# A change to a kernel

A Trainium2 kernel in Tile for eight cores. Each change is traced through the code before it is run; then its result is given, and at the end why.

## The inputs

From the reference program:

~~~python
D_MODEL = 1024
BATCH = 1
SEQ = 256
DEPTH = 2
HG_HEADS = 4
HG_DK = 128
HG_DV = 128
HG_WIDTH = HG_HEADS * HG_DV
HG_CHUNK = 64
DA_HEADS = 4
DA_HEAD_DIM = 64
DA_V_DIM = 2 * DA_HEAD_DIM
DA_WIDTH = DA_HEADS * DA_V_DIM
Q_BLOCK = 128
D_FF = 2816
N_EXPERTS = 8
TOP_K = 2
D_FF_EXPERT = 3584
N_DENSE = (DEPTH + 1) // 2
N_MOE = DEPTH // 2
ADA_CHUNKS = 6
EPS = 1e-6
IN_SIZES = (HG_HEADS * HG_DK, HG_HEADS * HG_DK, HG_WIDTH, HG_WIDTH,
            DA_HEADS * 2 * DA_HEAD_DIM, DA_HEADS * 2 * DA_HEAD_DIM, DA_WIDTH,
            D_MODEL, D_MODEL)
D_IN = sum(IN_SIZES)
kernel_name = "hybrid_hgrn2_diffattn_moe_adaln"
_drawn_inputs = setup_float32
def setup_float32(seed: int = 0) -> dict:
    key = jax.random.key(0)
    ks = jax.random.split(key, 24)
    f32 = jnp.float32
    D = D_MODEL
    def nrm(k, shape, scale):
        return jax.random.normal(k, shape, f32) * scale
    def gain(k, shape):
        return 1.0 + 0.05 * jax.random.normal(k, shape, f32)
    return {
        "x": nrm(ks[0], (BATCH, SEQ, D), 1.0),
        "c": nrm(ks[1], (BATCH, D), 1.0),
        "ada_w": nrm(ks[2], (DEPTH, D, ADA_CHUNKS * D), 0.5 * D ** -0.5),
        "ada_b": nrm(ks[3], (DEPTH, ADA_CHUNKS * D), 0.02),
        "norm_mix_g": gain(ks[4], (DEPTH, D)),
        "norm_ffn_g": gain(ks[5], (DEPTH, D)),
        "w_in": nrm(ks[6], (DEPTH, D, D_IN), D ** -0.5),
        "hgrn_lb_logits": nrm(ks[7], (DEPTH, HG_HEADS * HG_DK), 0.5),
        "hgrn_norm_g": gain(ks[8], (DEPTH, HG_DV)),
        "da_qnorm_g": gain(ks[9], (DEPTH, DA_HEAD_DIM)),
        "da_knorm_g": gain(ks[10], (DEPTH, DA_HEAD_DIM)),
        "da_lambda": nrm(ks[11], (DEPTH, 4, DA_HEAD_DIM), 0.1),
        "da_subln_g": gain(ks[12], (DEPTH, DA_V_DIM)),
        "w_branch_a": nrm(ks[13], (DEPTH, HG_WIDTH, D), HG_WIDTH ** -0.5),
        "w_branch_b": nrm(ks[14], (DEPTH, DA_WIDTH, D), DA_WIDTH ** -0.5),
        "w_out": nrm(ks[15], (DEPTH, D, D), D ** -0.5),
        "ffn_w1": nrm(ks[16], (N_DENSE, D, D_FF), D ** -0.5),
        "ffn_w3": nrm(ks[17], (N_DENSE, D, D_FF), D ** -0.5),
        "ffn_w2": nrm(ks[18], (N_DENSE, D_FF, D), D_FF ** -0.5),
        "moe_router": nrm(ks[19], (N_MOE, D, N_EXPERTS), D ** -0.5),
        "moe_w1": nrm(ks[20], (N_MOE, N_EXPERTS, D, D_FF_EXPERT), D ** -0.5),
        "moe_w3": nrm(ks[21], (N_MOE, N_EXPERTS, D, D_FF_EXPERT), D ** -0.5),
        "moe_w2": nrm(ks[22], (N_MOE, N_EXPERTS, D_FF_EXPERT, D), D_FF_EXPERT ** -0.5),
    }
def setup_float32(seed=0):
    import zlib
    import numpy as np
    out = dict(_drawn_inputs(seed))
    spreads = {}
    factors = {'hgrn_norm_g': 4.492,
     'da_qnorm_g': 5.262,
     'da_knorm_g': 4.406,
     'da_lambda': 2.669,
     'da_subln_g': 4.607}
    for name, (base, spread) in spreads.items():
        noise = np.random.default_rng([zlib.crc32(name.encode()), seed]).standard_normal(out[name].shape)
        drawn = base * np.exp(spread * noise) if base else spread * noise
        out[name] = __import__('jax').numpy.asarray(drawn.astype(out[name].dtype))
    for name, factor in factors.items():
        out[name] = (out[name] * factor).astype(out[name].dtype)
    return out
def setup_inputs():
    return {k: jnp.asarray(v).astype(jnp.bfloat16) for k, v in setup_float32(0).items()}
~~~

## The kernel

This version passes the check below. Parts that the changes do not touch are left out, as marked.

~~~python
import math
import numpy as np
import ml_dtypes
import concourse.bass as bass
from concourse import mybir
G8 = [list(range(8))]
BF = mybir.dt.bfloat16
FH = mybir.dt.float16
F32 = mybir.dt.float32
I32 = mybir.dt.int32
A = mybir.ActivationFunctionType
O = mybir.AluOpType
X = mybir.AxisListType.X
CORES = ("core_a", "core_b", "hbm")
# ... lines 15 to 21 stand in the diff
    return {
        "ada_w": (None, None, CORES),
        "ada_b": (None, CORES),
        "hgrn_lb_logits": (None, ("core_b", "hbm")),
        "w_branch_a": (None, None, CORES),
        "w_branch_b": (None, None, CORES),
        "w_out": (None, None, CORES),
# ... lines 29 to 32 left out
        "moe_w1": (None, CORES, None, None),
        "moe_w3": (None, CORES, None, None),
        "moe_w2": (None, CORES, None, None),
    }
def _tables():
    b = np.zeros((128, 704), np.float32)
    b[:, 0:128] = np.eye(128)
    b[0:64, 128:192] = 1.0
    b[64:128, 192:256] = 1.0
    b[:, 256:384] = np.triu(np.ones((128, 128)), 1)
    b[:, 384:512] = np.arange(1, 129)[None, :]
    s = np.arange(128)[:, None] % 32
    t = np.arange(32)[None, :]
    for i, B in enumerate([32, 16, 8, 4, 2]):
        h = B // 2
        b[:, 512 + 32 * i:544 + 32 * i] = (s // B == t // B) & (s % B < h) & (t % B >= h)
    b[:, 672:704] = s == t
    per = np.zeros((8, 128, 8 + 384), np.float32)
    for r in range(8):
        per[r, :, r] = 1.0
        slope = 2.0 ** (-8.0 * (r % 4 + 1) / 4)
        q = np.arange(128)[:, None]
        k = np.arange(256)[None, :]
        d0 = q - k[:, :128]
        d1 = q + 128 - k
        per[r, :, 8:136] = np.where(d0 >= 0, -slope * d0, NEG)
        per[r, :, 136:392] = np.where(d1 >= 0, -slope * d1, NEG)
    return b.astype(ml_dtypes.bfloat16), per.astype(ml_dtypes.bfloat16)
def kernel(tc, ins, outs):
    nc = tc.nc
    V, S, P, T = nc.vector, nc.scalar, nc.gpsimd, nc.tensor
    out = outs[0]
    pid = nc.partition_id()
    cb, cper = _tables()
    tb_b = nc.inline_tensor(cb, name="tabb")
    tb_p = nc.inline_tensor(cper, name="tabp")
    with tc.sbuf_pool(name="cst", bufs=1) as cst, \
# ... lines 70 to 72 left out
        def psum(dt=F32):
            return pp.tile([128, 512 if dt == F32 else 1024], dt, name="psb", tag="psb")
        def after(inst, marker):
            if marker is not None:
                tc.add_manual_dep(inst.ins, marker.ins.name, mybir.DependencyInfo(mybir.DependencyClass.Sync, mybir.DependencyReason.DATA),
                                  reason="weight stream pacing")
        acts, pend = [], []
        def order_only(inst, prev):
            tc.add_manual_dep(inst.ins, prev.ins.name, mybir.DependencyInfo(mybir.DependencyClass.NoSync, mybir.DependencyReason.SCHED_ONLY),
                              reason="activation table order")
        def act(*a, **kw):
            inst = S.activation(*a, **kw)
            for p in pend:
                order_only(inst, p)
            acts.append(inst)
            if len(acts) > 3:
                pend.clear()
            return inst
# ... lines 91 to 106 left out
        def kp(ap):
            return ap.rearrange("(k p) c -> p k c", p=128)
        def view(key, n, c, off=0):
            return ring(key)[:, off:off + n * c].rearrange("p (k c) -> p k c", c=c)
        pieces = []
        def piece(key, off, n, c, src, parts=128):
            pieces.append((key, off, n, c, src, parts))
        def add_ada(l):
            src = kp(ins["ada_w"][l])
            for h in range(2):
                piece(f"ada{l}{h}", 0, 4, 768, src[:, 4 * h:4 * h + 4])
        def add_win(l):
            src = kp(ins["w_in"][l])
            base = (pid % 4) * 128 + (pid // 4) * 2048
            for j in (1, 0, 2, 3):
                piece(f"wA{l}", 1024 * j, 8, 128, src[:, :, bass.ds(base + 512 * j, 128)])
            for j in range(2):
                piece(f"wB{l}", 1024 * j, 8, 128, src[:, :, bass.ds(pid * 128 + 3584 + 1024 * j, 128)])
# ... lines 125 to 131 stand in the diff
        piece("f1", 0, 8, 352, kp(ins["ffn_w1"][0]))
        piece("f3", 0, 8, 352, kp(ins["ffn_w3"][0]))
        piece("f2", 0, 2, 1024, kp(ins["ffn_w2"][0, 0:256]))
        piece("f2", 2048, 1, 1024, ins["ffn_w2"][0, 256:352].unsqueeze(1), 96)
# ... lines 136 to 138 left out
        for c in range(7):
            for nm, w in (("g", "moe_w1"), ("u", "moe_w3")):
# ... lines 141 to 147 left out
        def stream(n, marker=None):
            for _ in range(n):
                if ptr[0] >= len(pieces):
                    return
                key, off, k, c, src, parts = pieces[ptr[0]]
                if key not in ring_tiles and len(order) >= RING and order[len(order) - RING] not in consumed:
                    return
                ptr[0] += 1
                dst = view(key, k, c, off)
                if parts < 128:
# ... lines 158 to 191 stand in the diff
        iota1 = cB[:, 384:512]
        maskt = cB[:, 512:704].rearrange("p (l t) -> p l t", t=32)
        abias = cP[:, 8:392]
        onest = cst.tile([128, 128], BF, name="onest")
        P.memset(onest[:], 1.0)
        ones = onest[:]
        onesf = cst.tile([128, 256], F32, name="onesf")
        P.memset(onesf[:], 1.0)
        epst = cst.tile([128, 1], F32, name="epst")
        V.memset(epst[:], EPS)
        idh = cst.tile([128, 128], FH, name="idh")
# ... lines 203 to 274 stand in the diff
                shb = cst.tile([128, 2, 8], FH, name=f"shb{l}")
                V.tensor_copy(shb[:], fv[:, 0:4:3])
                own_t = cst.tile([128, 5, 8], F32, name=f"ownt{l}")
                oh = onehot[:].unsqueeze(1).broadcast_to([128, 2, 8])
                V.tensor_tensor(own_t[:, 0:2], res[:], oh, O.mult)
                V.tensor_tensor(own_t[:, 2:4], fv[:, 2:6:3], oh, O.mult)
                V.tensor_tensor(own_t[:, 4], fv[:, 3], onehot[:], O.mult)
                own = cst.tile([128, 5], F32, name=f"own{l}")
                V.tensor_reduce(own[:], own_t[:], X, O.add)
                return dict(fv=fv, a=res, shb=shb, own=own)
# ... lines 285 to 297 left out
            for t in range(2):
                T.transpose(ps[:, 128 * t:128 * t + 128], xo[:, t], ident)
            V.tensor_copy(xr[:], ps[:, 0:256])
            hT = xe.tile([128, 8, 256], FH, name="hT")
            for k in range(8):
                if k % 4 == 0:
                    ps = psum(dt=FH)
                pv = ps[:].rearrange("p (k t) -> p k t", k=4)
                for t in range(2):
                    T.transpose(pv[:, k % 4, 128 * t:128 * t + 128], xn[:, t, 128 * k:128 * k + 128], idh[:])
                if k % 2:
# ... lines 309 to 314 stand in the diff
            def bcast_rstd(full, tag):
# ... lines 316 to 326 stand in the diff
            def send_x(a_own):
                pay = wk.tile([128, 130], F32, name="pay", tag="pay")
                V.tensor_scalar(pay[:].bitcast(FH)[:, 0:256], xr[:], a_own, None, O.mult)
                sq = wk.tile([128, 256], BF, name="sqx", tag="sqx")
                act(sq[:], xr[:], A.Square)
                ps = psum()
                for t in range(2):
                    T.matmul(ps[:, t:t + 1], sq[:, 128 * t:128 * t + 128], ones[:, 0:1], start=True, stop=True)
                V.tensor_copy(pay[:, 128:130], ps[:, 0:2])
                return gather("x", pay[:])
            def sigmoid(dst, x, bias=None):
                if bias is None:
                    act(dst, x, A.Exp, scale=-1.0)
                else:
                    act(dst, x, A.Exp, scale=-1.0, bias=bias)
                V.tensor_scalar(dst, dst, 1e18, 1.0, O.min, O.add)
# ... lines 343 to 349 stand in the diff
                if R is not None:
                    psb = psum()
                    for j in range(6):
                        for k in range(8):
                            T.matmul(psb[:, j:j + 1], wcol(j)[:, k], bias_sh[:, k:k + 1], start=k == 0, stop=k == 7)
# ... lines 355 to 390 stand in the diff
                mk = None
                for k in range(4):
                    m = T.matmul(psA[:, 0:256], wpa[:, k], oall[:, k], start=k == 0, stop=k == 3)
                    mk = mk or m
# ... lines 395 to 398 left out
                V.tensor_tensor(ya[:, 0], psA[:, 0:256], sg[:, 0], O.mult)
                V.tensor_tensor(ya[:, 1], psB[:, 0:256], sg[:, 1], O.mult)
# ... lines 401 to 407 stand in the diff
                    m = T.matmul(ps[:, 0:256], wo[:, k], yall[:, k], start=k == 0, stop=k == 7)
                    mk = mk or m
                done(f"wB{l}")
                V.scalar_tensor_tensor(xr[:], ps[:, 0:256], AD[l]["own"][:, 2:3], xr[:], O.mult, O.add)
                yield mk
            def head_norm(wk, o, n, lhsT, gain, dst, tag):
                sq = wk.tile([128, 256], BF, name="hsq", tag="hsq" + tag)
                act(sq[:], o, A.Square)
                ps = psum()
                T.matmul(ps[:, 0:256], lhsT, sq[:], start=True, stop=True)
# ... lines 418 to 529 stand in the diff
                vt = wk.tile([128, 2, 128], FH, name="vt_d")
                V.tensor_copy(vt[:], psv[:, 0:256].rearrange("p (t c) -> p t c", t=2))
# ... lines 532 to 535 left out
                for c in range(2):
                    pr = slice(64 * c, 64 * c + 64)
                    ps = psum()
                    T.matmul(ps[:, 0:128], qn[pr, 0:128], kn[pr, 0:128], start=True, stop=True)
                    T.matmul(ps[:, 128:384], qn[pr, 128:256], kn[pr, :], start=True, stop=True)
                    V.tensor_tensor(sc[:, c], ps[:, 0:384], abias, O.add)
                    for i in range(2):
                        cr = slice(128 * i, 128 + 256 * i)
# ... lines 544 to 547 left out
                V.reciprocal(rl[:], lsum[:])
                V.tensor_scalar(rl[:, 2:4], rl[:, 2:4], nlam[:, l:l + 1], None, O.mult)
                w = wk.tile([128, 384], FH, name="wda")
                for i in range(2):
                    cr = slice(128 * i, 128 + 256 * i)
                    V.tensor_scalar(pe[:, 1, cr], pe[:, 1, cr], rl[:, 2 + i:3 + i], None, O.mult)
                    V.scalar_tensor_tensor(w[:, cr], pe[:, 0, cr], rl[:, i:i + 1], pe[:, 1, cr], O.mult, O.add)
                psw = psum(dt=FH)
                for i in range(3):
# ... lines 557 to 568 stand in the diff
                rs = wk.tile([128, 256], F32, name="hrso")
                rstd_from(rs[:], ps[:, 0:256], 128)
                V.tensor_tensor(op[:], og[:], rs[:], O.mult)
            mx0 = mixer(0, hT, None, None)
            mk = next(mx0)
            stream(9, mk)
            mk = next(mx0)
            xes.__exit__(None, None, None)
            stream(1, mk)
# ... lines 578 to 584 stand in the diff
            psb = psum()
            for i in range(2):
# ... lines 587 to 593 left out
            Rf = bcast_rstd(xa32, "f")
            with tc.sbuf_pool(name="ffp", bufs=1, reuse_waits="tile") as wf:
                table(SET_SILU)
                hid = wf.tile([128, 3, 256], BF, name="hid")
                mk = None
                for j in range(3):
                    c = cw[j]
                    tt = wf.tile([128, 2, 256], F32, name="ftt", tag=f"ftt{j}")
                    for i in range(2):
                        ps = psum()
                        for k in range(8):
                            m = T.matmul(ps[0:c, 0:256], fw(i)[:, k, 128 * j:128 * j + c], xa[:, k, 0:256], start=k == 0, stop=k == 7)
                            mk = mk or m
# ... lines 607 to 614 left out
                for d in range(8):
# ... lines 616 to 621 left out
                    else:
                        act(fo[:, d], ps[:, 0:256], A.Copy)
# ... lines 624 to 626 left out
                fr = gather("f", fo[:], rearrange="R p S f -> S p R f")
            ps = psum()
            mk = None
            for r in range(8):
                m = T.matmul(ps[:, 0:256], ident, fr[:, r], start=r == 0, stop=r == 7)
                mk = mk or m
# ... lines 633 to 639 stand in the diff
            mk = next(mx1)
            stream(1, mk)
            mk = next(mx1)
            stream(1, mk)
            pay = wk.tile([128, 154], F32, name="payr")
            xa2 = wk.tile([128, 256], FH, name="xa2")
            V.tensor_scalar(xa2[:], xr[:], AD1["own"][:, 1:2], None, O.mult)
            sq = wk.tile([128, 256], BF, name="sqx", tag="sqx")
            act(sq[:], xr[:], A.Square)
            shr = wk.tile([128, 128], FH, name="shr")
            V.tensor_copy(shr[:], AD1["own"][:, 4:5].broadcast_to([128, 128]))
            pst = psum(dt=FH)
            for t in range(2):
                T.transpose(pst[:, 128 * t:128 * t + 128], xa2[:, 128 * t:128 * t + 128], idh[:])
            psl = psum()
            T.matmul(psl[:, 18:26], shr[:], rt[:], start=True, stop=True)
            for t in range(2):
                T.matmul(psl[:, 9 * t:9 * t + 8], xa2[:, 128 * t:128 * t + 128], rt[:], start=True, stop=True)
                T.matmul(psl[:, 9 * t + 8:9 * t + 9], sq[:, 128 * t:128 * t + 128], ones[:, 0:1], start=True, stop=True)
# ... lines 659 to 665 stand in the diff
                rv = red[:, 0:18].rearrange("p (t c) -> p t c", c=9)
                rstd = wm.tile([128, 2], F32, name="mrstd")
                rstd_from(rstd[:], rv[:, :, 8], 1024)
                lg = wm.tile([128, 2, 8], F32, name="lg")
                for t in range(2):
                    V.scalar_tensor_tensor(lg[:, t], rv[:, t, 0:8], rstd[:, t:t + 1], red[:, 18:26], O.mult, O.add)
# ... lines 672 to 702 left out
                def select(dst, P_):
                    mk = None
                    for h in range(2):
                        ps = psum()
                        for k in range(4):
                            for t in range(2):
                                m = T.matmul(ps[:, 128 * k:128 * k + 128], rx[:, 4 * h + k, 128 * t:128 * t + 128], P_[:, t], start=t == 0, stop=t == 1)
                                mk = mk or m
# ... lines 711 to 713 left out
                mk = select(hE, Psel)
# ... lines 715 to 767 left out
                for t in range(2):
                    T.transpose(ps[:, 128 * t:128 * t + 128], xr[:, 128 * t:128 * t + 128], cF[:])
                g2r = wm.tile([128, 128], F32, name="g2r")
                V.tensor_copy(g2r[:], AD1["own"][:, 3:4].broadcast_to([128, 128]))
                T.matmul(ps[:, 256:384], g2r[:], cF[:], start=True, stop=True)
                V.tensor_copy(xtok[:], ps[:, 0:384].rearrange("p (a c) -> p a c", a=3))
                ps = psum()
                for r in range(8):
                    T.matmul(ps[:, 0:256], ident, mr[:, r].rearrange("p t c -> p (t c)"), start=r == 0, stop=r == 7)
                zf = wm.tile([128, 2, 128], F32, name="zf")
                zb = wm.tile([128, 2, 128], BF, name="zb")
# ... lines 779 to 785 stand in the diff
        P2 = wo.tile([128, 2, 128], FH, name="P2")
        for t in range(2):
            V.tensor_scalar(P2[:, t], iota1, pm[:, 2 + t:3 + t], rstd[:, t:t + 1], O.is_equal, O.mult)
        h2 = wo.tile([128, 8, 128], FH, name="h2")
# ... lines 790 to 817 left out
~~~

## The check

Each version is built for the chip and then run in the instruction-level simulator with its race detector on. The run must end, and the outputs must be finite and agree with the reference within bounds. A version can fail by a data race, a semaphore race, a deadlock, NaN or inf, wrong values, a read of memory that it has not written, or a refusal by the build. The simulator fills memory that was never written with NaN and refuses most reads of bytes that still belong to an earlier tile. Tile gives a tile its slot at its first write; tiles of one tag take their slots in the order in which the code first writes them, while other ready work may be reordered; a deadlock over slots is found when the kernel is built.

## Change 1, to the kernel above

~~~diff
--- before.py
+++ after.py
@@ -15,7 +15,7 @@
 EPS = 1e-6
 NEG = -1e30
 LV = [256, 128, 64, 32, 16, 8, 4, 2]
-RING = 13
+RING = 15
 SET_LN = "natural_log_exp_and_others"
 SET_SILU = "silu_and_others"
 def input_shard_spec():
@@ -125,7 +125,7 @@
         def add_out(l):
             piece(f"wB{l}", 2048, 4, 128, kp(ins["w_branch_a"][l]))
             piece(f"wB{l}", 2560, 4, 128, kp(ins["w_branch_b"][l]))
-            piece(f"wB{l}", 3072, 8, 128, kp(ins["w_out"][l]))
+            piece(f"wB{l}", 3072, 8, 128, ins["w_out"][l].rearrange("(p k) c -> p k c", k=8))
         add_ada(0)
         add_win(0)
         add_out(0)
@@ -158,34 +158,39 @@
                     dst = dst[0:parts]
                 after(nc.sync.dma_start(out=dst, in_=src), marker)
         table(SET_LN)
+        crow = cst.tile([8, 128], BF, name="crow")
         rows = cst.tile([128, 128], BF, name="rows")
         V.memset(rows[:], 0.0)
         cB = cst.tile([128, 704], BF, name="cB")
         cP = cst.tile([128, 392], BF, name="cP")
-        nc.scalar.dma_start(out=rows[0:8, :], in_=ins["c"][0].rearrange("(k p) -> k p", p=128))
+        nc.sync.dma_start(out=crow[:], in_=ins["c"][0].rearrange("(k p) -> k p", p=128))
         nc.scalar.dma_start(out=cB[:], in_=tb_b[:, :])
-        stream(2)
+        stream(1)
+        R_AB, R_NM, R_NF, R_HG, R_SL, R_LB, R_QN, R_KN, R_LV = 8, 20, 36, 52, 54, 56, 58, 60, 62
+        nc.scalar.dma_start(out=rows[8:20, :], in_=ins["ada_b"].rearrange("l (j p) -> (l j) p", p=128))
+        nc.scalar.dma_start(out=rows[20:36, :], in_=ins["norm_mix_g"].rearrange("l (j p) -> (l j) p", p=128))
+        nc.scalar.dma_start(out=rows[36:52, :], in_=ins["norm_ffn_g"].rearrange("l (j p) -> (l j) p", p=128))
+        stream(1)
         xes = tc.sbuf_pool(name="entry", bufs=1)
         xe = xes.__enter__()
         xt = xe.tile([128, 2, 1024], BF, name="xt")
         nc.sync.dma_start(out=xt[:], in_=ins["x"][0].rearrange("(t p) d -> p t d", p=128))
-        R_AB, R_NM, R_NF, R_HG, R_SL, R_LB, R_QN, R_KN, R_LV = 8, 20, 36, 52, 54, 56, 58, 60, 62
-        nc.scalar.dma_start(out=rows[8:20, :], in_=ins["ada_b"].rearrange("l (j p) -> (l j) p", p=128))
-        nc.scalar.dma_start(out=rows[20:36, :], in_=ins["norm_mix_g"].rearrange("l (j p) -> (l j) p", p=128))
-        nc.scalar.dma_start(out=rows[36:52, :], in_=ins["norm_ffn_g"].rearrange("l (j p) -> (l j) p", p=128))
-        nc.scalar.dma_start(out=rows[52:54, :], in_=ins["hgrn_norm_g"][:, :])
-        nc.scalar.dma_start(out=rows[54:56, :], in_=ins["da_subln_g"][:, :])
-        nc.scalar.dma_start(out=rows[56:58, :], in_=ins["hgrn_lb_logits"][:, :])
-        for hh in range(2):
-            nc.scalar.dma_start(out=rows[58:60, 64 * hh:64 * hh + 64], in_=ins["da_qnorm_g"][:, :])
-            nc.scalar.dma_start(out=rows[60:62, 64 * hh:64 * hh + 64], in_=ins["da_knorm_g"][:, :])
-        nc.scalar.dma_start(out=rows[62:70, 0:64], in_=ins["da_lambda"].rearrange("l a d -> (l a) d"))
+        xo = xe.tile([128, 2, 128], BF, name="xo")
+        nc.scalar.dma_start(out=cP[:], in_=tb_p[bass.ds(pid, 1)].rearrange("o p c -> (o p) c"))
+        stream(4)
+        rows2 = cst.tile([128, 128], BF, name="rows2")
+        P.memset(rows2[:], 0.0)
+        nc.scalar.dma_start(out=rows2[52:54, :], in_=ins["hgrn_norm_g"][:, :])
+        nc.scalar.dma_start(out=rows2[54:56, :], in_=ins["da_subln_g"][:, :])
+        nc.scalar.dma_start(out=rows2[56:58, :], in_=ins["hgrn_lb_logits"][:, :])
+        for R_, nm in ((R_QN, "da_qnorm_g"), (R_KN, "da_knorm_g")):
+            nc.scalar.dma_start(out=rows2[R_:R_ + 2, :].rearrange("l (h d) -> l h d", h=2),
+                                in_=ins[nm][:, :].unsqueeze(1).broadcast_to([2, 2, 64]))
+        nc.scalar.dma_start(out=rows2[62:70, 0:64], in_=ins["da_lambda"].rearrange("l a d -> (l a) d"))
         rt = cst.tile([128, 8], BF, name="rt")
         nc.scalar.dma_start(out=rt[:], in_=ins["moe_router"][0])
-        nc.sync.dma_start(out=cP[:], in_=tb_p[bass.ds(pid, 1)].rearrange("o p c -> (o p) c"))
-        xo = xe.tile([128, 2, 128], BF, name="xo")
+        stream(2)
         nc.sync.dma_start(out=xo[:], in_=ins["x"][0].rearrange("(t p) d -> p t d", p=128)[:, :, bass.ds(pid * 128, 128)])
-        stream(6)
         ident = cB[:, 0:128]
         bones = cB[:, 128:256]
         triu = cB[:, 256:384]
@@ -203,72 +208,57 @@
         V.tensor_copy(idh[:], ident)
         cF = cst.tile([128, 128], F32, name="cF")
         P.tensor_copy(cF[:], ident)
+        vec = cst.tile([128, 128], F32, name="vec")
+        ps = psum(dt=BF)
+        T.transpose(ps[:, 0:8], crow[:], ident[0:8, 0:8])
+        tmp = cst.tile([128, 4, 8], F32, name="cst_tmp")
+        V.tensor_copy(tmp[:, 3], ps[:, 0:8])
+        act(tmp[:, 0], tmp[:, 3], A.Exp, scale=-1.0)
+        V.tensor_scalar(tmp[:, 1], tmp[:, 0], 1e18, 1.0, O.min, O.add)
+        V.reciprocal(tmp[:, 2], tmp[:, 1])
+        cs = cst.tile([128, 8], FH, name="cs")
+        V.tensor_tensor(cs[:], tmp[:, 3], tmp[:, 2], O.mult)
         ps = psum(dt=BF)
         T.transpose(ps[:, 0:128], rows[:], ident)
-        vec = cst.tile([128, 128], F32, name="vec")
-        V.tensor_copy(vec[:], ps[:, 0:128])
-        tmp = cst.tile([128, 4, 8], F32, name="cst_tmp")
-        act(tmp[:, 0], vec[:, 0:8], A.Exp, scale=-1.0)
-        V.tensor_scalar(tmp[:, 1], tmp[:, 0], 1.0, None, O.add)
-        V.reciprocal(tmp[:, 2], tmp[:, 1])
-        cs = cst.tile([128, 8], FH, name="cs")
-        V.tensor_tensor(cs[:], vec[:, 0:8], tmp[:, 2], O.mult)
+        V.tensor_copy(vec[:, 8:52], ps[:, 8:52])
         onehot = cst.tile([128, 8], F32, name="onehot")
         V.tensor_copy(onehot[:], cP[:, 0:8])
-        lvv = vec[:, R_LV:R_LV + 8].rearrange("p (l b) -> p l b", b=2)
-        lamp = cst.tile([128, 4], F32, name="lamp")
-        V.tensor_tensor(lamp[:], lvv[:, :, 0], lvv[:, :, 1], O.mult)
-        lampb = cst.tile([128, 2, 4], BF, name="lampb")
-        V.tensor_copy(lampb[:, 0], lamp[:])
-        V.tensor_tensor(lampb[:, 1], lamp[:], lampb[:, 0], O.subtract)
-        ps = psum()
-        for i in range(2):
-            T.matmul(ps[:, 0:4], ones, lampb[:, i], start=i == 0, stop=i == 1)
-        lams = cst.tile([128, 4], F32, name="lams")
-        act(lams[:], ps[:, 0:4], A.Exp)
-        nlam = cst.tile([128, 2], F32, name="nlam")
-        lam_init = [0.8 - 0.6 * math.exp(-0.3 * l) for l in range(2)]
-        gq = cst.tile([128, 2], F32, name="gq")
-        gsl = cst.tile([128, 2], F32, name="gsl")
-        V.tensor_scalar(gq[:], vec[:, R_QN:R_QN + 2], 0.125, None, O.mult)
-        for l in range(2):
-            V.tensor_tensor(nlam[:, l:l + 1], lams[:, 2 * l + 1:2 * l + 2], lams[:, 2 * l:2 * l + 1], O.subtract)
-            V.tensor_scalar(nlam[:, l:l + 1], nlam[:, l:l + 1], -lam_init[l], None, O.add)
-            V.tensor_scalar(gsl[:, l:l + 1], vec[:, R_SL + l:R_SL + l + 1], 1.0 - lam_init[l], None, O.mult)
-        lb = cst.tile([128, 4], F32, name="lb")
-        V.tensor_tensor(lb[:, 0:1], vec[:, R_LB:R_LB + 1], vec[:, R_LB + 1:R_LB + 2], O.subtract)
-        act(lb[:, 1:2], lb[:, 0:1], A.Exp)
-        V.tensor_scalar(lb[:, 1:2], lb[:, 1:2], 1.0, None, O.add)
-        V.reciprocal(lb[:, 2:3], lb[:, 1:2])
-        V.tensor_scalar(lb[:, 3:4], lb[:, 2:3], -1.0, 1.0, O.mult, O.add)
         agt = {}
         for n, sh, dt in (("ada0", [128, 8, 6], F32), ("ada1", [128, 8, 6], F32), ("o", [128, 8, 256], FH), ("y", [128, 8, 256], FH),
-                          ("x", [128, 8, 130], F32), ("f", [128, 8, 256], BF), ("r", [128, 8, 154], F32),
-                          ("m", [128, 8, 2, 128], BF), ("z", [128, 2, 1024], BF)):
+                          ("x", [128, 8, 154], F32), ("f", [128, 8, 256], BF)):
             agt[n] = wk.tile(sh, dt, name="ag_" + n)
+        agv = {n: agt[n][:] for n in ("ada0", "ada1", "o", "y", "f")}
+        agv["x"] = agt["x"][:, :, 0:130]
+        agv["r"] = agt["x"][:]
+        agv["m"] = agt["f"][:].rearrange("p r (t c) -> p r t c", t=2)
+        agv["z"] = agt["o"][:].bitcast(BF).rearrange("p r f -> p (r f)").rearrange("p (t d) -> p t d", t=2)
         nsem = 13
         with tc.collective(replica_groups=G8, shared_outs=[t[:] for t in agt.values()], sems=nsem) as cc:
             sem_i = [0]
-            def gather(name, src, repeat="R p f -> S p R f", rearrange=None):
+            def gather(name, src, repeat="R p f -> S p R f", rearrange=None, sizes=None):
                 sem = cc.sems[sem_i[0]]
                 sem_i[0] += 1
-                dst = agt[name]
+                dst = agv[name]
                 if rearrange:
-                    inc = cc.remote_dma_broadcast_einops(dst[:], src, remote_sem=sem, rearrange=rearrange)
+                    inc = cc.remote_dma_broadcast_einops(dst, src, remote_sem=sem, rearrange=rearrange)
                 else:
-                    inc = cc.remote_dma_broadcast_einops(dst[:], src, remote_sem=sem, repeat=repeat)
-                cc.wait_inc(sem, inc, acquire=[dst[:]])
+                    inc = cc.remote_dma_broadcast_einops(dst, src, remote_sem=sem, repeat=repeat, sizes=sizes)
+                cc.wait_inc(sem, inc, acquire=[dst])
                 return dst
             def ada_layer(l):
                 ps = psum()
-                for j in range(6):
-                    for k in range(8):
-                        T.matmul(ps[:, j:j + 1], view(f"ada{l}{k // 4}", 4, 768)[:, k % 4, 128 * j:128 * j + 128], cs[:, k:k + 1], start=k == 0, stop=k == 7)
+                for h in range(2):
+                    for j in range(6):
+                        for k in range(4):
+                            T.matmul(ps[:, 6 * h + j:6 * h + j + 1], view(f"ada{l}{h}", 4, 768)[:, k, 128 * j:128 * j + 128],
+                                     cs[:, 4 * h + k:4 * h + k + 1], start=k == 0, stop=k == 3)
                 done(f"ada{l}0", f"ada{l}1")
                 mine = wk.tile([128, 6], F32, name="ada_m", tag=f"ada_m{l}")
-                V.tensor_tensor(mine[:], ps[:, 0:6], vec[:, R_AB + 6 * l:R_AB + 6 * l + 6], O.add)
+                adb = wk.tile([128, 6], F32, name="ada_b", tag=f"ada_b{l}")
+                V.tensor_tensor(adb[:], ps[:, 0:6], vec[:, R_AB + 6 * l:R_AB + 6 * l + 6], O.add)
+                V.tensor_tensor(mine[:], ps[:, 6:12], adb[:], O.add)
                 full = gather(f"ada{l}", mine[:])
-                fv = full[:].rearrange("p r j -> p (r j)").rearrange("p (c k) -> p c k", k=8)
+                fv = full.rearrange("p r j -> p (r j)").rearrange("p (c k) -> p c k", k=8)
                 res = cst.tile([128, 2, 8], F32, name=f"adaA{l}")
                 V.scalar_tensor_tensor(res[:, 0], fv[:, 1], 1.0, vec[:, R_NM + 8 * l:R_NM + 8 * l + 8], O.add, O.mult)
                 V.scalar_tensor_tensor(res[:, 1], fv[:, 4], 1.0, vec[:, R_NF + 8 * l:R_NF + 8 * l + 8], O.add, O.mult)
@@ -309,6 +299,37 @@
                     act(hT[:, k], pv[:, k % 4], A.Identity, scale=AD0["a"][:, 0, k:k + 1], bias=AD0["fv"][:, 0, k:k + 1])
                 else:
                     V.tensor_scalar(hT[:, k], pv[:, k % 4], AD0["a"][:, 0, k:k + 1], AD0["fv"][:, 0, k:k + 1], O.mult, O.add)
+            ps = psum(dt=BF)
+            T.transpose(ps[:, 0:128], rows2[:], ident)
+            V.tensor_copy(vec[:, 52:128], ps[:, 52:128])
+            lvv = vec[:, R_LV:R_LV + 8].rearrange("p (l b) -> p l b", b=2)
+            lamp = cst.tile([128, 4], F32, name="lamp")
+            V.tensor_tensor(lamp[:], lvv[:, :, 0], lvv[:, :, 1], O.mult)
+            lampb = cst.tile([128, 2, 4], BF, name="lampb")
+            V.tensor_copy(lampb[:, 0], lamp[:])
+            V.tensor_tensor(lampb[:, 1], lamp[:], lampb[:, 0], O.subtract)
+            ps = psum()
+            for i in range(2):
+                T.matmul(ps[:, 0:4], ones, lampb[:, i], start=i == 0, stop=i == 1)
+            lams = cst.tile([128, 4], F32, name="lams")
+            act(lams[:], ps[:, 0:4], A.Exp)
+            nlam = cst.tile([128, 2], F32, name="nlam")
+            lam_init = [0.8 - 0.6 * math.exp(-0.3 * l) for l in range(2)]
+            gq = cst.tile([128, 2], F32, name="gq")
+            gsl = cst.tile([128, 2], F32, name="gsl")
+            V.tensor_scalar(gq[:], vec[:, R_QN:R_QN + 2], 0.125, None, O.mult)
+            for l in range(2):
+                V.tensor_tensor(nlam[:, l:l + 1], lams[:, 2 * l + 1:2 * l + 2], lams[:, 2 * l:2 * l + 1], O.subtract)
+                V.tensor_scalar(nlam[:, l:l + 1], nlam[:, l:l + 1], -lam_init[l], None, O.add)
+                V.tensor_scalar(gsl[:, l:l + 1], vec[:, R_SL + l:R_SL + l + 1], 1.0 - lam_init[l], None, O.mult)
+            lb = cst.tile([128, 4], F32, name="lb")
+            V.tensor_tensor(lb[:, 0:1], vec[:, R_LB:R_LB + 1], vec[:, R_LB + 1:R_LB + 2], O.subtract)
+            act(lb[:, 1:2], lb[:, 0:1], A.Exp)
+            V.tensor_scalar(lb[:, 1:2], lb[:, 1:2], 1.0, None, O.add)
+            V.reciprocal(lb[:, 2:3], lb[:, 1:2])
+            V.tensor_scalar(lb[:, 3:4], lb[:, 2:3], -1.0, 1.0, O.mult, O.add)
+            lnp = cst.tile([128, 1], F32, name="lnp")
+            act(lnp[:], lb[:, 3:4], A.Ln)
             def rstd_from(dst, src, n):
                 act(dst, src, A.Ln, scale=1.0 / n, bias=epst[:])
                 return act(dst, dst, A.Exp, scale=-0.5)
@@ -316,11 +337,11 @@
                 tot = wk.tile([128, 2], F32, name="tot", tag="tot" + tag)
                 V.tensor_reduce(tot[:], full[:, :, 128:130].rearrange("p r t -> p t r"), X, O.add)
                 rstd_from(tot[:], tot[:], 1024)
-                rep = wk.tile([128, 2, 128], F32, name="rep", tag="rep")
+                rep = wk.tile([128, 2, 128], FH, name="rep", tag="rep")
                 V.tensor_copy(rep[:], tot[:].unsqueeze(2).broadcast_to([128, 2, 128]))
                 ps = psum()
                 for t in range(2):
-                    T.matmul(ps[:, 128 * t:128 * t + 128], rep[:, t], cF[:], start=True, stop=True)
+                    T.matmul(ps[:, 128 * t:128 * t + 128], rep[:, t], idh[:], start=True, stop=True)
                 R = wk.tile([128, 256], F32, name="R", tag="R")
                 act(R[:], ps[:, 0:256], A.Copy)
                 return R
@@ -343,7 +364,11 @@
                 act(dst, dst, A.Ln)
                 act(dst, dst, A.Exp, scale=-1.0)
             def mixer(l, hsrc, R, bias_sh):
-                pj = wk.tile([128, 6, 256], F32, name="pj", tag="pj")
+                pj = wk.tile([128, 2, 256], F32, name="pj", tag="pj")
+                qk = wk.tile([128, 2, 256], FH, name="qk", tag="qk")
+                vb = wk.tile([128, 256], FH, name="vb", tag="vb")
+                gt = wk.tile([128, 2, 256], F32, name="gt", tag="gt")
+                dst = [qk[:, 1], pj[:, 0], vb[:], pj[:, 1], gt[:, 0], gt[:, 1]]
                 bias = None
                 def wcol(j):
                     return view(f"wA{l}", 8, 128, 1024 * j) if j < 4 else view(f"wB{l}", 8, 128, 1024 * (j - 4))
@@ -355,36 +380,41 @@
                     bias = wk.tile([128, 6], F32, name="pbias")
                     V.tensor_copy(bias[:], psb[:, 0:6])
                     R = R()
-                def block(j):
+                def block_mm(j):
                     ps = psum()
                     first = None
                     for k in range(8):
                         m = T.matmul(ps[:, 0:256], wcol(j)[:, k], hsrc[:, k, 0:256], start=k == 0, stop=k == 7)
                         first = first or m
+                    return ps, first
+                def block_ev(j, ps):
                     if R is None:
-                        act(pj[:, j], ps[:, 0:256], A.Copy)
+                        act(dst[j], ps[:, 0:256], A.Copy)
                     else:
-                        V.tensor_tensor(pj[:, j], ps[:, 0:256], R[:], O.mult)
-                        act(pj[:, j], pj[:, j], A.Identity, bias=bias[:, j:j + 1])
-                    return first
-                mk = block(1)
-                block(0)
-                block(2)
-                block(3)
+                        t = wk.tile([128, 256], F32, name="evt", tag=f"evt{j % 2}")
+                        V.tensor_tensor(t[:], ps[:, 0:256], R[:], O.mult)
+                        act(dst[j], t[:], A.Identity, bias=bias[:, j:j + 1])
+                mk = None
+                for j in (1, 0, 2, 3):
+                    ps, m = block_mm(j)
+                    block_ev(j, ps)
+                    mk = mk or m
                 done(f"wA{l}")
+                ps4 = block_mm(4)[0]
+                ps5 = block_mm(5)[0]
                 op = wk.tile([128, 256], FH, name="op", tag="op")
                 yield mk
                 with tc.If(pid < 4) as cmp:
                     with tc.sbuf_pool(name=f"hgp{l}", bufs=1, reuse_waits="tile") as ph:
-                        hg_body(l, pj, op, ph)
+                        hg_body(l, pj, qk, vb, op, ph)
                 with cmp.Else():
                     with tc.sbuf_pool(name=f"dap{l}", bufs=1, reuse_waits="tile") as ph:
-                        da_body(l, pj, op, ph)
+                        da_body(l, pj, qk, vb, op, ph)
                 oall = gather("o", op[:])
-                block(4)
-                block(5)
+                block_ev(4, ps4)
+                block_ev(5, ps5)
                 sg = wk.tile([128, 2, 256], F32, name="sg", tag="sg")
-                sigmoid(sg[:], pj[:, 4:6])
+                sigmoid(sg[:], gt[:])
                 wpa = view(f"wB{l}", 8, 128, 2048)
                 wo = view(f"wB{l}", 8, 128, 3072)
                 psA = psum()
@@ -401,7 +431,7 @@
                 yb = wk.tile([128, 256], FH, name="yb", tag="yb")
                 V.tensor_tensor(yb[:], ya[:, 0], ya[:, 1], O.add)
                 yield mk
-                yall = gather("y", yb[:])
+                yall = gather("y", yb[:], repeat="R (a b) f -> S (R a) b f", sizes={"b": 8})
                 ps = psum()
                 mk = None
                 for k in range(8):
@@ -418,112 +448,113 @@
                 rs = wk.tile([128, 256], F32, name="hrs", tag="hrs" + tag)
                 rstd_from(rs[:], ps[:, 0:256], n)
                 V.scalar_tensor_tensor(dst, o, gain, rs[:], O.mult, O.mult)
-            def hg_body(l, pj, op, wk):
-                q, z, vi, g = pj[:, 0], pj[:, 1], pj[:, 2], pj[:, 3]
+                return ps
+            def hg_body(l, pj, qk, vb, op, wk):
+                z, g = pj[:, 0], pj[:, 1]
                 a = wk.tile([128, 4, 256], F32, name="hga")
                 na, e, ln, ls = a[:, 0], a[:, 1], a[:, 2], a[:, 3]
                 V.scalar_tensor_tensor(na, z, -1.0, z, O.mult, O.min)
                 act(e, na, A.Exp)
                 act(ln, e, A.Ln, bias=1.0)
                 V.scalar_tensor_tensor(ls, z, 0.0, ln, O.min, O.subtract)
-                kt = wk.tile([128, 256], F32, name="hgk")
+                kd = wk.tile([128, 256], F32, name="hgkd")
                 f = wk.tile([128, 256], F32, name="hgf")
+                b2 = wk.tile([128, 2, 256], F32, name="hgb")
                 act(f[:], ls, A.Exp)
-                P.tensor_tensor(kt[:], ls, z, O.subtract)
-                act(kt[:], kt[:], A.Exp)
-                if l == 1:
+                if l == 0:
+                    V.tensor_tensor_scan(b2[:, 1], onesf[:], ls, 0.0, O.mult, O.add)
+                    V.tensor_tensor(kd[:], ls, z, O.subtract)
+                    act(qk[:, 0], kd[:], A.Exp)
+                else:
+                    V.tensor_tensor(kd[:], ls, z, O.subtract)
                     V.tensor_scalar(f[:], f[:], lb[:, 3:4], lb[:, 2:3], O.mult, O.add)
                     V.tensor_scalar(f[:], f[:], 1e-18, None, O.max)
                     act(ls, f[:], A.Ln)
-                    V.tensor_scalar(kt[:], kt[:], lb[:, 3:4], None, O.mult)
-                b = wk.tile([128, 256], F32, name="hgb")
-                V.tensor_tensor_scan(b[:], onesf[:], ls, 0.0, O.mult, O.add)
+                    act(qk[:, 0], kd[:], A.Exp, bias=lnp[:])
+                    V.tensor_tensor_scan(b2[:, 1], onesf[:], ls, 0.0, O.mult, O.add)
+                V.tensor_scalar(b2[:, 0], b2[:, 1], -1.0, None, O.mult)
+                D = wk.tile([128, 7, 256], F32, name="hgD")
+                F = wk.tile([128, 7, 256], FH, name="hgF")
                 Wl = wk.tile([128, 8, 256], FH, name="hgW")
-                D = wk.tile([128, 7, 256], F32, name="hgD")
-                qk = wk.tile([128, 2, 256], FH, name="hgqk")
-                act(qk[:, 0], q, A.Copy)
-                act(qk[:, 1], kt[:], A.Copy)
-                for i, B in enumerate(LV[:7]):
-                    h = B // 2
-                    n = 256 // B
-                    bv = b[:].rearrange("p (n b) -> p n b", b=B)
-                    dv = D[:, i].rearrange("p (n b) -> p n b", b=B)
-                    wv = Wl[:, i].rearrange("p (n b) -> p n b", b=B)
-                    qv = q.rearrange("p (n b) -> p n b", b=B)
-                    kv = kt[:].rearrange("p (n b) -> p n b", b=B)
-                    V.tensor_tensor(dv, bv, bv[:, :, h - 1:h].broadcast_to([128, n, B]), O.subtract)
-                    act(dv[:, :, 0:h], dv[:, :, 0:h], A.Exp, scale=-1.0)
-                    act(dv[:, :, h:B], dv[:, :, h:B], A.Exp)
-                    V.tensor_tensor(wv[:, :, h:B], dv[:, :, h:B], qv[:, :, h:B], O.mult)
-                    P.tensor_tensor(wv[:, :, 0:h], dv[:, :, 0:h], kv[:, :, 0:h], O.mult)
-                P.tensor_tensor(Wl[:, 7], f[:], q, O.mult)
+                def halves(tile, h, mid):
+                    n = 128 // h
+                    if mid:
+                        return bass.AP(tile[:].tensor, h - 1, [[512, 128], [2 * h, n], [256, 2], [0, h]])
+                    return bass.AP(tile[:].tensor, 0, [[512, 128], [2 * h, n], [256 + h, 2], [1, h]])
+                def lv(t, i, h):
+                    return t[:, i].rearrange("p (n a b) -> p n a b", a=2, b=h)
+                hs = [B // 2 for B in LV]
+                for i in range(7):
+                    (P if i >= 5 else V).tensor_tensor(lv(D, i, hs[i]), halves(b2, hs[i], False), halves(b2, hs[i], True), O.subtract)
+                    if i in (0, 2, 4, 6):
+                        i0 = max(i - 1, 0)
+                        act(F[:, i0:i + 1], D[:, i0:i + 1], A.Exp)
+                        for m in range(i0, i + 1):
+                            V.tensor_tensor(lv(Wl, m, hs[m]), lv(F, m, hs[m]), halves(qk, hs[m], False), O.mult)
+                P.tensor_tensor(Wl[:, 7], f[:], qk[:, 1], O.mult)
                 STt = wk.tile([128, 384], FH, name="hgST")
                 P.memset(STt[:], 0.0)
+                psv = psum(dt=FH)
+                for t in range(2):
+                    T.transpose(psv[:, 128 * t:128 * t + 128], vb[:, 128 * t:128 * t + 128], idh[:])
+                vt = wk.tile([128, 2, 128], FH, name="vt_h")
+                V.tensor_copy(vt[:], psv[:, 0:256].rearrange("p (t c) -> p t c", t=2))
                 psS = psum()
-                T.matmul(psS[:, 128:256], Wl[:, 0, 0:128], Wl[:, 0, 128:256], start=True, stop=True)
-                psS2 = psum()
+                T.matmul(psS[:, 0:128], Wl[:, 0, 0:128], Wl[:, 0, 128:256], start=True, stop=True)
+                act(STt[:, 128:256], psS[:, 0:128], A.Copy)
                 for t in range(2):
                     o0 = 128 * t
-                    T.matmul(psS2[0:64, 64 * t:64 * t + 64], Wl[:, 1, o0:o0 + 64], Wl[:, 1, o0 + 64:o0 + 128], start=True, stop=True)
-                psS3 = psum()
+                    T.matmul(psS[0:64, 128 + 64 * t:192 + 64 * t], Wl[:, 1, o0:o0 + 64], Wl[:, 1, o0 + 64:o0 + 128], start=True, stop=True)
                 for t in range(2):
                     for hh in range(2):
                         o0 = 128 * t + 64 * hh
-                        T.matmul(psS3[64 * hh:64 * hh + 32, 32 * t:32 * t + 32], Wl[:, 2, o0:o0 + 32], Wl[:, 2, o0 + 32:o0 + 64], start=True, stop=True)
+                        T.matmul(psS[64 * hh:64 * hh + 32, 256 + 32 * t:288 + 32 * t], Wl[:, 2, o0:o0 + 32], Wl[:, 2, o0 + 32:o0 + 64], start=True, stop=True)
+                Sv = STt[:].rearrange("p (a c) -> p a c", a=3)[:, 0:3:2]
+                act(Sv[0:64, :, 64:128], psS[0:64, 128:256].rearrange("p (a c) -> p a c", a=2), A.Copy)
+                for hh in range(2):
+                    act(Sv[64 * hh:64 * hh + 32, :, 64 * hh + 32:64 * hh + 64],
+                        psS[64 * hh:64 * hh + 32, 256:320].rearrange("p (a c) -> p a c", a=2), A.Copy)
                 psG = psum()
                 Gv = psG[:, 0:384].rearrange("p (l t c) -> p l t c", l=6, t=2)
-                for i in (5, 4, 0, 1, 2, 3):
+                for i in (5, 0, 1, 2, 3, 4):
                     for j in range(8):
                         pr = slice(32 * (j % 4), 32 * (j % 4) + 32)
                         cr = slice(32 * j, 32 * j + 32)
                         if i == 5:
-                            lh, rh = qk[:, 1, cr], qk[:, 0, cr]
+                            lh, rh = qk[:, 0, cr], qk[:, 1, cr]
                         elif i == 4:
-                            lh, rh = qk[:, 1, cr], Wl[:, 7, cr]
+                            lh, rh = qk[:, 0, cr], Wl[:, 7, cr]
                         else:
                             lh, rh = Wl[:, 3 + i, cr], Wl[:, 3 + i, cr]
                         T.matmul(Gv[pr, i, j // 4], lh, rh, start=True, stop=True, tile_position=(0, 32 * (j % 4)))
                 Gm = wk.tile([128, 6, 2, 32], F32, name="hgG")
                 V.tensor_tensor(Gm[:], Gv, maskt.unsqueeze(2).broadcast_to([128, 6, 2, 32]), O.mult)
-                Gr = wk.tile([128, 2, 32], F32, name="hgGr")
-                V.tensor_reduce(Gr[:], Gm[:].rearrange("p l t c -> p t c l"), X, O.add)
-                act(STt[:, 128:256], psS[:, 128:256], A.Copy)
-                Sv = STt[:].rearrange("p (a c) -> p a c", a=3)[:, 0:3:2]
-                act(Sv[0:64, :, 64:128], psS2[0:64, 0:128].rearrange("p (a c) -> p a c", a=2), A.Copy)
-                for hh in range(2):
-                    act(Sv[64 * hh:64 * hh + 32, :, 64 * hh + 32:64 * hh + 64],
-                                 psS3[64 * hh:64 * hh + 32, 0:64].rearrange("p (a c) -> p a c", a=2), A.Copy)
-                for j in range(4):
-                    V.tensor_copy(Sv[32 * j:32 * j + 32, :, 32 * j:32 * j + 32], Gr[32 * j:32 * j + 32])
-                vb = wk.tile([128, 256], FH, name="vb_h")
-                P.tensor_copy(vb[:], vi)
-                psv = psum(dt=FH)
-                for t in range(2):
-                    T.transpose(psv[:, 128 * t:128 * t + 128], vb[:, 128 * t:128 * t + 128], idh[:])
-                vt = wk.tile([128, 2, 128], FH, name="vt_h")
-                act(vt[:], psv[:, 0:256].rearrange("p (t c) -> p t c", t=2), A.Copy)
+                Gr = wk.tile([128, 2, 32], FH, name="hgGr")
+                with nc.allow_low_precision(reason="the masks are disjoint: one term of each sum is not zero"):
+                    V.tensor_reduce(Gr[:], Gm[:].rearrange("p l t c -> p t c l"), X, O.add)
                 gs = wk.tile([128, 256], F32, name="gs_h")
                 sigmoid(gs[:], g)
                 P.tensor_tensor(gs[:], gs[:], g, O.mult)
                 pso = psum()
                 T.matmul(pso[:, 0:256], vt[:, 0], STt[:, 0:256], start=True, stop=False)
-                T.matmul(pso[:, 128:256], vt[:, 1], STt[:, 256:384], start=False, stop=True)
+                T.matmul(pso[:, 128:256], vt[:, 1], STt[:, 256:384], start=False, stop=False)
+                for j in range(8):
+                    pr = slice(32 * (j % 4), 32 * (j % 4) + 32)
+                    T.matmul(pso[:, 32 * j:32 * j + 32], vt[pr, j // 4], Gr[pr, j // 4], start=False, stop=j == 7, tile_position=(32 * (j % 4), 0))
                 sq = wk.tile([128, 256], BF, name="hsqh")
                 act(sq[:], pso[:, 0:256], A.Square)
                 og = wk.tile([128, 256], F32, name="og_h")
                 V.scalar_tensor_tensor(og[:], pso[:, 0:256], vec[:, R_HG + l:R_HG + l + 1], gs[:], O.mult, O.mult)
-                ps = psum()
+                ps = psS
                 T.matmul(ps[:, 0:256], ones, sq[:], start=True, stop=True)
                 rs = wk.tile([128, 256], F32, name="hrsh")
                 rstd_from(rs[:], ps[:, 0:256], 128)
                 V.tensor_tensor(op[:], og[:], rs[:], O.mult)
-            def da_body(l, pj, op, wk):
+            def da_body(l, pj, qk, vb, op, wk):
                 qn = wk.tile([128, 256], FH, name="qn")
                 kn = wk.tile([128, 256], FH, name="kn")
-                head_norm(wk, pj[:, 1], 64, bones, vec[:, R_KN + l:R_KN + l + 1], kn[:], "k")
-                head_norm(wk, pj[:, 0], 64, bones, gq[:, l:l + 1], qn[:], "q")
-                vb = wk.tile([128, 256], FH, name="vb_d")
-                P.tensor_copy(vb[:], pj[:, 2])
+                psk = head_norm(wk, pj[:, 0], 64, bones, vec[:, R_KN + l:R_KN + l + 1], kn[:], "k")
+                psq = head_norm(wk, qk[:, 1], 64, bones, gq[:, l:l + 1], qn[:], "q")
                 psv = psum(dt=FH)
                 for t in range(2):
                     T.transpose(psv[:, 128 * t:128 * t + 128], vb[:, 128 * t:128 * t + 128], idh[:])
@@ -557,12 +588,12 @@
                     T.transpose(psw[:, 128 * i:128 * i + 128], w[:, 128 * i:128 * i + 128], idh[:])
                 wT = wk.tile([128, 384], FH, name="wT")
                 V.tensor_copy(wT[:], psw[:, 0:384])
-                pso = psum()
+                pso = psk
                 T.matmul(pso[:, 0:256], vt[:, 0], wT[:, 0:256], start=True, stop=False)
                 T.matmul(pso[:, 128:256], vt[:, 1], wT[:, 256:384], start=False, stop=True)
                 sq = wk.tile([128, 256], BF, name="hsqo")
                 act(sq[:], pso[:, 0:256], A.Square)
-                ps = psum()
+                ps = psq
                 T.matmul(ps[:, 0:256], ones, sq[:], start=True, stop=True)
                 og = wk.tile([128, 256], F32, name="og_d")
                 V.tensor_scalar(og[:], pso[:, 0:256], gsl[:, l:l + 1], None, O.mult)
@@ -578,7 +609,7 @@
             mk = next(mx0)
             stream(1, mk)
             xa32 = send_x(AD0["own"][:, 1:2])
-            xa = xa32[:].bitcast(FH)
+            xa = agt["x"][:].bitcast(FH)
             cw = [128, 128, 96]
             def fw(i):
                 return view(("f1", "f3")[i], 8, 352)
@@ -633,7 +664,7 @@
             V.scalar_tensor_tensor(xr[:], ps[:, 0:256], AD0["own"][:, 3:4], xr[:], O.mult, O.add)
             stream(4, mk)
             xa32 = send_x(AD1["own"][:, 0:1])
-            xa = xa32[:].bitcast(FH)
+            xa = agt["x"][:].bitcast(FH)
             mx1 = mixer(1, xa, lambda: bcast_rstd(xa32, "m"), AD1["shb"][:, 0])
             mk = next(mx1)
             stream(9, mk)
@@ -659,7 +690,7 @@
             act(pay[:].bitcast(FH)[:, 0:256], pst[:, 0:256], A.Copy)
             V.tensor_copy(pay[:, 128:154], psl[:, 0:26])
             rf = gather("r", pay[:])
-            rx = rf[:].bitcast(FH)
+            rx = rf.bitcast(FH)
             with tc.sbuf_pool(name="moe", bufs=1, reuse_waits="tile") as wm:
                 red = wm.tile([128, 26], F32, name="red")
                 V.tensor_reduce(red[:], rf[:, :, 128:154].rearrange("p r c -> p c r"), X, O.add)
@@ -779,7 +810,7 @@
                 V.tensor_tensor(zf[:], ps[:, 0:256].rearrange("p (t c) -> p t c", t=2), xtok[:, 2:3].broadcast_to([128, 2, 128]), O.mult)
                 V.tensor_tensor(zb[:], zf[:], xtok[:, 0:2], O.add)
                 za = gather("z", zb[:], repeat="R p t c -> S p t (R c)")
-                nc.sync.dma_start(out=out[0].rearrange("(t p) d -> p t d", p=128), in_=za[:])
+                nc.sync.dma_start(out=out[0].rearrange("(t p) d -> p t d", p=128), in_=za)
 def overflow(tc, nc, ins, wm, psum, pm, rstd, rr, iota1, select, ptrans, yov):
     V, S, T = nc.vector, nc.scalar, nc.tensor
     with tc.sbuf_pool(name="ovf", bufs=1, reuse_waits="tile") as wo:
~~~

### Trace

1. The hunks in order.
- `RING` goes from 13 to 15. `w_out` loads as `(p k) c`.
- `c` gets its own tile `crow`, the late vectors move to `rows2`, and the `stream` calls are split 1+1+4+2.
- `vec` is filled in two parts. `r`, `m` and `z` become views of the tiles `x`, `f` and `o`. `gather` returns an AP. `ada_layer` uses 12 PSUM columns.
- The lambda and `lb` work moves after `hT`; `lnp` is new. `rep` becomes FH.
- `mixer` splits `pj` into `pj`, `qk`, `vb`, `gt` and holds `ps4` and `ps5` over the `If`. The `y` gather is re-laid.
- `hg_body` uses raw APs in `halves`, packs `psS`, and adds the `Gr` term into `pso` by row-tiled matmuls. `da_body` reuses `psk` and `psq`.

2. Does `w_out` still meet the right rows of y? Partition p, slot k now holds row 8p+k. The gather `R (a b) f -> S (R a) b f` with b=8 sends channel 128R+8a+b to partition 16R+a, slot b, and 8(16R+a)+b is the same channel. R=0,a=0,b=0 gives 0; R=3,a=5,b=2 gives 426 on both sides; R=7,a=15,b=7 gives 1023. The source groups its partitions as (a b), and the Trainium skill's DMA page warns of an SBUF pattern that steps partitions in a later dim. Here (a b) is one contiguous run of 128 partitions, so it can be carried as `[128, 256]`; the lowering is not printed.

3. Is every byte of `vec` written before it is read? `cs` now comes from `tmp[:, 3]`, copied from the transpose of `crow` with `ident[0:8, 0:8]`: input [8,128], output [128,8], all BF. Columns 8:52 are copied before `ada_layer`, which reads 8:20 and 20:52. Columns 52:128 come from `rows2`, memset whole and then filled at 52:70. `gq`, `lb`, `nlam` and `lnp` are set before `mixer(0, ...)`. Columns 0:8 have no printed reader left.

4. Are the weights there when blocks 4 and 5 run before the first yield? Pieces for layer 0 are 2 of ada, 4 of `wA0`, 2 of `wB0`. The streams 1+1+4+2 issue eight, just enough for `view("wB0", ...)` at offsets 0 and 1024. For `mx1` the printed calls issue 8+9+1+1+4=23. Lines 136 to 138 are left out, so the place of layer 1's pieces is not visible and is not guessed at.

5. Can a fast core overwrite an aliased buffer that another core still reads?
- `r` lands in `x`: its readers (blocks 0 to 5, `bcast_rstd`) all feed `yb`, and a core sends `r` only after the y gather from everyone.
- `m` lands in `f`: the reads at `T.matmul(ps[:, 0:256], ident, fr[:, r], ...)` feed `xr`, which precedes the second `send_x`.
- `z` lands in `o`: the `oall` reads feed y.

Each chain is closed by a gather. Sizes agree: 8×256 half words make 2×1024 for `z`, and `xa` rows are 308 halves, of which 0:256 are read. Printed gathers use 2+2+2+2+1+1+1+1=12 semaphores of 13.

6. `ada_layer`: group h=0,j=0 ends at k=3 before the next `start`. Columns 0:6 and 6:12 are completed sums, and clearing bits leaves the data. Each add reads one PSUM operand. Closed.

7. Do the raw APs compute the old levels? For h=128, n=1: a=0 reads `b2` at 0.. (−b), a=1 at 256+128 (+b in the second half), and mid is at 127 and 383. Thus D is b[mid]−b[i], then b[i]−b[mid]. For h=16, n=8, trip n=3 starts at 96 and 368, mids at 111 and 367. For h=2, n=64, the last trip starts at 252 and 510, within 512. The same pattern on `qk` picks k in the first half and q in the second. `act` covers levels 0, 1:3, 3:5, 5:7. `kd` is formed before `ls` is overwritten in layer 1, and exp(kd+`lnp`) equals the old product. Values hold.

8. PSUM slots over the `If`: `ps4` and `ps5` are written before it and read after it in the code. `hg_body` takes psv, psS, psG, pso, four; `da_body` takes psk, psq, psv, two `ps`, psw, six. The pool's `bufs` is left out. Reuse of `psS`, `psk` and `psq` follows their last reads, which are tracked.

9. `psS`: columns 0:128, 128:256 and 256:320 are separate finished groups of full row height. A ScalarE read of 0:128 lies between writes in the same bank; engine pairs within one tile are serialized. The diagonal blocks of `STt` stay zero, so the `Gr` term must be added elsewhere.

10. That place is `T.matmul(pso[:, 32 * j:32 * j + 32], vt[pr, j // 4], Gr[pr, j // 4], start=False, stop=j == 7, tile_position=(32 * (j % 4), 0))`. Column arithmetic is right: j=0 writes 0:32, j=5 writes 160:192 from partitions 32:64 and t=1, j=7 writes 224:256. The bits are set by the first `start=True` over 0:256, so each adds.

11. What orders these eight writes against each other? j=0,1,2,3 sit at row tiles 0, 32, 64, 96, and all write one bank over all 128 partitions. The Trainium skill's TensorE page says that matmuls on different row groups run concurrently, starting about 4 ns apart. Its PSUM page says that different row tiles may not write one bank at the same time, that software must order them, and that two such writes into one bank × quadrant raise `PSUM_COLLISION` at 4 or more fp32 columns. Each write here has 32 columns. Disjoint columns do not help, since the clash is by bank and quadrant.

12. Does any line order them? They are consecutive on one queue with no other engine between; within one tile two TensorE instructions get queue order only. The `Gv` loop differs: its `tile_position=(0, 32 * (j % 4))` gives column tiles on disjoint partitions. The two halves in `da_body` use rows 0:64 and 64:128, but each c takes its own `psum()`. No printed line separates the `Gr` writes, so this suspicion stays open as a bank conflict.

13. Remaining places. `rep` in FH against `idh` loses about 2^-11 of rstd. `Gr` in FH sums disjoint masks and is wrapped in `allow_low_precision`. `evt` alternates two tags. Space grows by two ring slots and `hgF`, among others, while three gather tiles vanish; the total cannot be formed.

14. Weighing: arithmetic, aliasing and first writes close. The one access that nothing orders is the set of row-tiled accumulations into `pso`, met in the first `hg_body`. Expected is a PSUM bank conflict between matmuls of different row tiles. The doubt is whether the check models concurrency inside TensorE; if it does not, the version should pass.

Verdict before the run: it fails with a data race (chance of passing: 47 in 100).

### Result

The version failed with a data race.

~~~text
concourse.bass_interp.WorkerRaceCondition: Worker process crashed during simulation: 1 (exit code 1), 2 (exit code 1), 3 (exit code 1), 4 (exit code 1)
Worker 1 raised bass_rust.PsumBankConflict: PSUM bank conflict (core 0): PE WRITE(psb_520) and the earlier PE WRITE(psb_520) both use PSUM bank 7, partitions 0-31, and nothing orders them: the earlier instruction is PE instruction #358 and engine PE is only synchronized with PE instructions through #356. PSUM collision: two Tensor Engine matmuls from different row tiles (stationary operands at SBUF partitions 0 and 32, tiling mode 32x128) write the same PSUM bank quadrant (partitions 0-127 and 0-127) without ordering. The PE array runs different row tiles of one tiling mode concurrently; on tr [cut]
Prior Instruction I-523 :  PE Matmult wait:S[DVE_88]>=61 out=[dt.float32@psb_520_set:[[512, 128], [1, 32]]] in=[dt.float16@hgGr_512_set:[[64, 32], [1, 32]], dt.float16@vt_h_447_set:[[256, 32], [1, 128]]] start_tensor_calc=False stop_tensor_calc=False tile_size=(32, 128) tile_position=(0, 0) ldweights=False  update:S[PE_88]++1 layer=timed_kernel
Current Instruction I-524 :  PE Matmult out=[dt.float32@psb_520_set+32:[[512, 128], [1, 32]]] in=[dt.float16@hgGr_512_set+2048:[[64, 32], [1, 32]], dt.float16@vt_h_447_set+8192:[[256, 32], [1, 128]]] start_tensor_calc=False stop_tensor_calc=False tile_size=(32, 128) tile_position=(32, 0) ldweights=False  layer=timed_kernel
Prior Instruction Traceback:
File "kernel.py", line 606, in kernel
mk = next(mx0)
File "kernel.py", line 409, in mixer
hg_body(l, pj, qk, vb, op, ph)
File "kernel.py", line 543, in hg_body
T.matmul(pso[:, 32 * j:32 * j + 32], vt[pr, j // 4], Gr[pr, j // 4], start=False, stop=j == 7, tile_position=(32 * (j % 4), 0))
Current Instruction Trace
~~~

## Trying a fix

Steps 10 to 12 found it. The message's I-523 and I-524 are iterations j=0 and j=1 of the `Gr` loop in `hg_body`: positions (0, 0) and (32, 0), tiling mode 32x128, both writing `psb_520` in bank 7, with PE synchronized only through #356, before #358. The message is cut after the collision text.

~~~diff
--- before.py
+++ after.py
@@ -533,4 +533,6 @@
                 with nc.allow_low_precision(reason="the masks are disjoint: one term of each sum is not zero"):
                     V.tensor_reduce(Gr[:], Gm[:].rearrange("p l t c -> p t c l"), X, O.add)
+                for j in range(4):
+                    V.tensor_copy(Sv[32 * j:32 * j + 32, :, 32 * j:32 * j + 32], Gr[32 * j:32 * j + 32])
                 gs = wk.tile([128, 256], F32, name="gs_h")
                 sigmoid(gs[:], g)
@@ -538,8 +540,5 @@
                 pso = psum()
                 T.matmul(pso[:, 0:256], vt[:, 0], STt[:, 0:256], start=True, stop=False)
-                T.matmul(pso[:, 128:256], vt[:, 1], STt[:, 256:384], start=False, stop=False)
-                for j in range(8):
-                    pr = slice(32 * (j % 4), 32 * (j % 4) + 32)
-                    T.matmul(pso[:, 32 * j:32 * j + 32], vt[pr, j // 4], Gr[pr, j // 4], start=False, stop=j == 7, tile_position=(32 * (j % 4), 0))
+                T.matmul(pso[:, 128:256], vt[:, 1], STt[:, 256:384], start=False, stop=True)
                 sq = wk.tile([128, 256], BF, name="hsqh")
                 act(sq[:], pso[:, 0:256], A.Square)
~~~

Four VectorE copies put `Gr` on the zero diagonal blocks of `STt`, disjoint from the ScalarE blocks, and two full-height matmuls then carry the whole sum, so no row tiles meet in `pso`. The terms are the same and no tile or PSUM slot is added. The run stopped in the first `hg_body`, so the re-laid `y` gather, the aliased `x`, `f` and `o` buffers and the FH roundings are still untested; that is the main risk. Chance of passing: 83 in 100.

The patched version passed the check.

The run confirms the cure: with the row-tiled `Gr` matmuls gone the check passes, and the later gathers and aliased buffers pass with it (the patched version was not run on a chip). It gives up one part of the change, the sum of `Gr` straight into `pso`, and an overlap: the first matmul into `pso` now also waits for the four copies into `STt`. No other printed place needs mending.

## Why change 1 failed

The rule that decides is on the Trainium skill's PSUM page: different row tiles of one tiling mode must not write one bank quadrant unordered. Before the change `V.tensor_copy` put the diagonal blocks into `STt`, and only matmuls over all 128 rows wrote `pso`. A chip would be harmed too (not run): the page measures error 1004 at 4 or more fp32 columns, and here there are 32.

The trace in hindsight. The verdict was right, and steps 10 to 12 decided it.

Two steps are false in a count. Step 4 gives layer 0 only 2 pieces of `wB0`, but `add_out(0)` adds three more, for 11 pieces with those of ada and `wA0`. Its conclusion stands: the eight pieces issued are those of `add_ada(0)` and `add_win(0)`, and blocks 4 and 5 need no later one. Step 5, "Printed gathers use 2+2+2+2+1+1+1+1=12", includes an `m` gather that is not printed. Without it the terms come to 11, and the `ada_layer` calls that give two of those are in left-out lines as well. The same step says that blocks 0 to 5 all feed `yb`, which is too wide: on cores 4 to 7 no printed line of `da_body` reads `pj[:, 1]`, which block 3 fills. Its reads of `x` are still over in time, because blocks 3 and 5 share the tag `evt1`, so the evacuation of block 5 waits for that of block 3, and it does feed `yb`.

The failing run settles the doubt in step 14: concurrency inside TensorE is modelled. Steps 4, 8 and 13 left the layer 1 pieces, the `bufs` count and the space total to unseen lines. The patched version keeps all three as they were, adds no tile, and passes. The trace named no second fault, and the run showed none.

To carry over. When a change issues matmuls of different row tiles with nothing to order them, check whether they write the same PSUM bank quadrant. Disjoint columns and queue order do not make that safe for row tiles of one tiling mode.
